# A change to a kernel

A Trainium2 kernel in Tile. Each change is traced through the code before it is run; then its result is given, and at the end why.

## The inputs

From the reference program:

~~~python
D_MODEL = 1024
BATCH = 1
SEQ = 256
DEPTH = 2
PL_DIM = 256
EPS = 1e-6
A_WIDTH = 512
A_GROUPS = 8
CONV_W = 3
SB_HEADS = 8
SB_HEAD_DIM = 64
SB_WIDTH = SB_HEADS * SB_HEAD_DIM
Q_BLOCK = 128
IN_EVEN = 3 * A_WIDTH + 3 * SB_WIDTH
MIX_EVEN = A_WIDTH + SB_WIDTH
C_WIDTH = 2048
C_GROUPS = 8
C_GROUP_DIM = C_WIDTH // C_GROUPS
CHUNK = 128
N_GROUPS = 4
EXP_PER_GROUP = 8
N_EXPERTS = N_GROUPS * EXP_PER_GROUP
TOP_K = 2
D_EXPERT = 256
N_EVEN = (DEPTH + 1) // 2
N_ODD = DEPTH // 2
kernel_name = "hybrid_conv_stickbreak_gmlp_hmoe"
_drawn_inputs = setup_inputs
def setup_inputs(seed: int = 0) -> dict:
    key = jax.random.key(seed)
    ks = jax.random.split(key, 24)
    D = D_MODEL
    return {
        "x": _nrm(ks[0], (BATCH, SEQ, D), 1.0),
        "p": _nrm(ks[1], (DEPTH, BATCH, SEQ, PL_DIM), 1.0),
        "norm_mix": _gain(ks[2], (DEPTH, D)),
        "norm_ffn": _gain(ks[3], (DEPTH, D)),
        "norm_pl": _gain(ks[4], (DEPTH, D)),
        "final_norm": _gain(ks[5], (D,)),
        "w_in_even": _nrm(ks[6], (N_EVEN, D, IN_EVEN), D ** -0.5),
        "conv_w_even": _nrm(ks[7], (N_EVEN, CONV_W, A_WIDTH), CONV_W ** -0.5),
        "w_out_even": _nrm(ks[8], (N_EVEN, MIX_EVEN, D), MIX_EVEN ** -0.5),
        "w_in_odd": _nrm(ks[9], (N_ODD, D, 2 * C_WIDTH), D ** -0.5),
        "g_v_odd": _gain(ks[10], (N_ODD, C_WIDTH)),
        "w_s_odd": _nrm(ks[11], (N_ODD, C_GROUPS, CHUNK, CHUNK), CHUNK ** -0.5),
        "b_s_odd": 1.0 + _nrm(ks[12], (N_ODD, C_GROUPS, CHUNK), 0.02),
        "w_out_odd": _nrm(ks[13], (N_ODD, C_WIDTH, D), C_WIDTH ** -0.5),
        "router_c": _nrm(ks[14], (DEPTH, D, N_GROUPS), D ** -0.5),
        "router_c_b": _nrm(ks[15], (DEPTH, N_GROUPS), 0.01),
        "router_f": _nrm(ks[16], (DEPTH, D, N_EXPERTS), D ** -0.5),
        "router_f_b": _nrm(ks[17], (DEPTH, N_EXPERTS), 0.01),
        "moe_w1": _nrm(ks[18], (DEPTH, N_EXPERTS, D, D_EXPERT), D ** -0.5),
        "moe_w3": _nrm(ks[19], (DEPTH, N_EXPERTS, D, D_EXPERT), D ** -0.5),
        "moe_w2": _nrm(ks[20], (DEPTH, N_EXPERTS, D_EXPERT, D), D_EXPERT ** -0.5),
        "w_pe": _nrm(ks[21], (DEPTH, PL_DIM, D), PL_DIM ** -0.5),
        "w_pg": _nrm(ks[22], (DEPTH, D, D), D ** -0.5),
    }
def setup_inputs(seed=0):
    import zlib
    import numpy as np
    out = dict(_drawn_inputs(seed))
    spreads = {}
    factors = {'norm_pl': 34.405,
     'final_norm': 7.271,
     'g_v_odd': 25.588,
     'b_s_odd': 17.959,
     'router_c_b': 24.66,
     'router_f_b': 3.669}
    for name, (base, spread) in spreads.items():
        noise = np.random.default_rng([zlib.crc32(name.encode()), seed]).standard_normal(out[name].shape)
        drawn = base * np.exp(spread * noise) if base else spread * noise
        out[name] = __import__('jax').numpy.asarray(drawn.astype(out[name].dtype))
    for name, factor in factors.items():
        out[name] = (out[name] * factor).astype(out[name].dtype)
    return out
~~~

## The kernel

This version passes the check below. Parts that the changes do not touch are left out, as marked.

~~~python
from contextlib import ExitStack
import concourse.bass as bass
import concourse.tile as tile
from concourse import mybir
from concourse.bass import ds
F32 = mybir.dt.float32
F32R = mybir.dt.float32r
BF16 = mybir.dt.bfloat16
I32 = mybir.dt.int32
AF = mybir.ActivationFunctionType
ALU = mybir.AluOpType
AX = mybir.AxisListType
P = 128
T = 256
D = 1024
KD = 8
EPS = 1e-6
NG = 4
EPG = 8
NQ = 8
CAP = 32
NE = 32
DE = 256
HEADS = 8
NEG = -1.0e30
BUFS = 25
SPARE = 1
HOLD = (9, 2, 9, 8, 8, 6, 8, 2)
MOE_HOLD = (1, 5, 10, 6, 1, 1, 0)
UP_PIECES = 2
DOWN_PIECES = 2
MIX_PIECES = 1
AHEAD = 2
OVER_AT = 5
REST_AT = 3
WARM = 28
GAP_WARM = 40
PE_AT = 4
ALIGN = 64
FFN_C, PL_C, MIX_C, NCOL = 28, 44, 60, 68
EVEN_ENG = "aadaad"
def body(tc, x, p, norm_mix, norm_ffn, norm_pl, final_norm,
# ... lines 43 to 49 left out
    cp = ctx.enter_context(tc.tile_pool(name="cp", bufs=1))
    rawp = ctx.enter_context(tc.tile_pool(name="rawp", bufs=BUFS))
    ap_ = ctx.enter_context(tc.tile_pool(name="actp", bufs=2))
    sp_ = ctx.enter_context(tc.tile_pool(name="smallp", bufs=2))
    pp = ctx.enter_context(tc.tile_pool(name="pp", bufs=2, space=bass.MemoryType.PSUM))
    def f(a):
        return a.bitcast(F32)
    def psum(name, tag="mm", dt=F32):
        n = 1024 if tag == "y" else 512
        return pp.tile([P, n], dt, name=name, tag=tag)
    def big(name, shape, dt=F32):
        return rawp.tile(shape, dt, name=name, tag="raw")
# ... lines 62 to 64 left out
    def carve(name, *widths):
        t, o, views = big(name, [P, 2048]), 0, []
        for w in widths:
            views.append(t[:, o:o + w])
            o += w
        return views
    def act(name, shape, dt=F32):
        tag = act_tag.get(name, name)
        return ap_.tile(shape, dt, name=name, tag=tag, bufs=2 if tag in twice else 1)
    pairs = ("gts", "ss", "rstd", "msq")
    def small(name, shape, dt=F32):
        return sp_.tile(shape, dt, name=name, tag=name, bufs=2 if name in pairs else 1)
    loads, units = [], []
    pos = {"load": 0, "split": 0, "take": 0, "hold": HOLD[0]}
    raws = {}
    done = {}
    def add_unit(srcs, eng="a", pieces=None, col=None):
        loads.append(srcs)
        width = sum(src.shape[1] * src.shape[2] for src, _ in srcs)
        units.append((width, eng, pieces or max(MIX_PIECES, len(srcs)), col))
    def emit_loads():
        while (pos["load"] < len(loads)
               and len(raws) + 2 * len(done) + 1 + SPARE + pos["hold"] <= BUFS):
            i = pos["load"]
            raw = rawp.tile([P, 2048], F32, name="raw", tag="raw")
            for src, o in loads[i]:
                a, b = src.shape[1], src.shape[2]
                nc.sync.dma_start(raw[:, o:o + a * b].rearrange("p (a b) -> p a b", b=b), src)
            raws[i] = raw
            pos["load"] += 1
    def split_pieces(i, apart=False):
        width, eng, pieces, col = units[i]
        wh = rawp.tile([P, 2048], F32R, name="wh", tag="raw")
        wl = rawp.tile([P, 2048], F32R, name="wl", tag="raw")
        raw = raws.pop(i)
        done[i] = (wh, wl)
        def hi(j):
            c = slice(j * width // pieces, (j + 1) * width // pieces)
            if col is not None:
                nc.scalar.activation(wh[:, c], raw[:, c], AF.Copy, scale=cols[:, col + j:col + j + 1])
            elif eng == "a":
                nc.scalar.copy(wh[:, c], raw[:, c])
            else:
                nc.vector.tensor_copy(wh[:, c], raw[:, c])
        def lo(j):
            c = slice(j * width // pieces, (j + 1) * width // pieces)
            if col is not None:
                nc.vector.scalar_tensor_tensor(wl[:, c], raw[:, c], cols[:, col + j:col + j + 1],
                                               f(wh[:, c]), op0=ALU.mult, op1=ALU.subtract)
            else:
                nc.vector.tensor_tensor(wl[:, c], raw[:, c], f(wh[:, c]), op=ALU.subtract)
        def piece(j):
            hi(j)
            lo(j)
        if apart:
            return [(lambda j=j: hi(j), lambda j=j: lo(j)) for j in range(pieces)]
        return [lambda j=j: piece(j) for j in range(pieces)]
    def ahead(n=None, between=None):
# ... lines 123 to 133 left out
        if between is not None:
            between()
    def take(b, defer=False, keep=False):
        i = pos["take"]
        ahead(1 if defer else AHEAD + 1)
        pos["take"] += 1
        if not keep:
            for j in [j for j in done if j < i]:
                done.pop(j)
            emit_loads()
        return [w[:, 0:units[i][0]].rearrange("p (a b) -> p a b", b=b) for w in done[i]]
    def take_raw(n, b):
        first = pos["take"]
        pos["take"] += n
        pos["split"] = max(pos["split"], pos["take"])
        for j in [j for j in done if j < first]:
            done.pop(j)
        return first, [raws[first + i].rearrange("p (a b) -> p a b", b=b) for i in range(n)]
    def drop_raw(first, n):
        for i in range(first, first + n):
            raws.pop(i)
        emit_loads()
    def col_chunk(w, c0, parts=1, **kw):
        v = w[:, c0:c0 + 256].rearrange("(k p) n -> p k n", p=P)
        n = KD // parts
        add_unit([(v[:, i * n:(i + 1) * n, :], i * n * 256) for i in range(parts)],
                 **kw)
    def row_chunks(w, c0, col=None):
        v = w[:, c0:c0 + 512].rearrange("(k p) n -> p k n", p=P)
        for k0 in (0, 4):
            add_unit([(v[:, k0:k0 + 4, :], 0)], pieces=None if col is None else 4,
                     col=None if col is None else col + k0)
    def out_chunk(w, kt, **kw):
        add_unit([(w.rearrange("(k p) n -> p k n", p=P)[:, kt:kt + 2, :], 0)], **kw)
    def pe_unit(li):
        add_unit([(w_pe[li].rearrange("(p j) n -> p j n", j=2), 0)], pieces=2)
    def moe_units(li):
        def four(w, q, k):
            for e in range(4 * q, 4 * q + 4):
                add_unit([(w[li, e].rearrange("(p k) n -> p k n", k=k), 0)], None)
        for q in range(NQ):
            four(moe_w1, q, KD)
            if q > 0:
                four(moe_w2, q - 1, 2)
            if q == PE_AT:
                pe_unit(li)
            four(moe_w3, q, KD)
        four(moe_w2, NQ - 1, 2)
# ... lines 182 to 189 left out
    EVEN_ORDER = [4, 0, 6, 2]
    for i, kt in enumerate(EVEN_ORDER):
        out_chunk(wo, kt)
    def layer_units(li):
        moe_units(li)
        for c0 in (0, 512):
            row_chunks(w_pg[li], c0, PL_C + 8 * li)
# ... lines 197 to 206 left out
    def mm3(ps, xs, ws, start, stop, between=None):
        n = len(xs)
        seq = ([(x[0], w[0]) for x, w in zip(xs, ws)] + [(x[1], w[0]) for x, w in zip(xs, ws)]
               + [(x[0], w[1]) for x, w in zip(xs, ws)])
        for i, (x, w) in enumerate(seq):
            nc.tensor.matmul(ps, x, w, start=start and i == 0, stop=stop and i == 3 * n - 1)
            if i == 2 * n - 1 and between is not None:
                between()
    h = cp.tile([P, 2, D], F32, name="h")
# ... lines 216 to 221 left out
    ones_b = cp.tile([P, P], BF16, name="ones_b")
    nc.vector.memset(ones_b, 1.0)
    mhalf = cp.tile([P, 2], F32, name="mhalf")
# ... lines 225 to 231 left out
    ident = cp.tile([P, P], F32, name="ident")
    nc.vector.tensor_scalar(ident, jp, 0.0, None, op0=ALU.is_equal)
    ident_b = cp.tile([P, P], BF16, name="ident_b")
    nc.vector.tensor_copy(ident_b, ident)
    negmask = cp.tile([P, P], BF16, name="negmask")
    nc.vector.tensor_scalar(negmask, jp, 0.0, NEG, op0=ALU.is_le, op1=ALU.mult)
    upper_b = cp.tile([P, P], BF16, name="upper_b")
    nc.vector.tensor_scalar(upper_b, jp, 0.0, None, op0=ALU.is_gt)
    slots = cp.tile([P, CAP], F32, name="slots")
    nc.gpsimd.iota(slots, pattern=[[1, CAP]], base=-1000, channel_multiplier=0,
                   allow_small_or_imprecise_dtypes=True)
    own = cp.tile([P, 2, EPG], F32, name="own")
# ... lines 244 to 248 left out
    thr = cp.tile([P, 8, 8], F32, name="thr")
# ... lines 250 to 255 left out
    gffn = cp.tile([P, 2, KD], F32, name="gffn")
    nc.gpsimd.dma_start(gffn, norm_ffn.rearrange("l (p k) -> p l k", k=KD))
    cp.tile([P, ALIGN // 4], F32, name="pad")
    nc.gpsimd.dma_start(rows[0:12, :], conv_w_even[0].rearrange("i (j c) -> (i j) c", c=P))
    nc.gpsimd.dma_start(rows[12:28, :], g_v_odd[0].rearrange("(j c) -> j c", c=P))
    gcols = cp.tile([P, 8], F32, name="gcols")
    cols = cp.tile([P, NCOL], F32, name="cols")
    conv_c, gv_c = 0, 12
    def make_cols(dst, src, n, warm=0):
        tpc = psum("tpc", "tp")
        for _ in range(warm):
            nc.tensor.matmul(tpc[:, 128:256], ones_b, ones_b, start=True, stop=True)
        nc.tensor.transpose(tpc[:, 0:n], src, ident[0:n, 0:n])
        nc.vector.tensor_copy(dst, tpc[:, 0:n])
    def router_operands(li):
        wr = cp.tile([P, KD, 36], F32, name=f"wr{li}", tag="wr")
        nc.gpsimd.dma_start(wr[:, :, 0:NG], router_c[li].rearrange("(k p) n -> p k n", p=P))
        nc.gpsimd.dma_start(wr[:, :, NG:36], router_f[li].rearrange("(k p) n -> p k n", p=P))
        br = cp.tile([P, 36], F32, name=f"br{li}", tag="br", bufs=2)
        nc.gpsimd.dma_start(br[:, 0:NG], router_c_b[li:li + 1, :].to_broadcast([P, NG]))
        nc.gpsimd.dma_start(br[:, NG:36], router_f_b[li:li + 1, :].to_broadcast([P, NE]))
        return wr, br
    class Norm:
        def __init__(self):
            self.ss = small("ss", [P, 2, 2])
            self.r = None
        def square(self, tt, n):
            c = slice(n * 512, (n + 1) * 512)
            junk = act("junk", [P, 512], BF16)
            nc.scalar.activation(junk, h[:, tt, c], AF.Square, scale=1.0 / 32.0,
                                 accum_out=self.ss[:, tt, n:n + 1])
        def rstd(self, tts=(0, 1)):
            if self.r is None:
                self.r = small("rstd", [P, 2])
            s = slice(tts[0], tts[-1] + 1)
            rstd_of(self.r[:, s], self.ss[:, s, 0], self.ss[:, s, 1])
            return self.r
        def rows(self):
            ps = psum("rb", "tp")
            for tt in range(2):
                nc.tensor.transpose(ps[:, tt * P:(tt + 1) * P],
                                    self.r[:, tt:tt + 1].to_broadcast([P, P]), ident)
            rb = act("rbc", [P, T])
            nc.vector.tensor_copy(rb, ps[:, 0:T])
            return rb
    def rstd_of(r, a, b):
        e = small("msq", [P, 2])[:, 0:a.shape[1]]
        nc.vector.scalar_tensor_tensor(e, a, EPS, b, op0=ALU.add, op1=ALU.add)
        nc.gpsimd.tensor_tensor(r, e, mhalf[:, 0:a.shape[1]], op=ALU.pow)
    def turned(tt, n):
        tp = psum("tp", "tp")
        for j in range(4):
            k = 4 * n + j
            nc.tensor.transpose(tp[:, j * P:(j + 1) * P], h[:, tt, k * P:(k + 1) * P], ident)
        return tp.rearrange("p (k t) -> p k t", t=P)
    def turn(tt, n, hi, lo, col=None):
        tv = turned(tt, n)
        dh = hi[:, 4 * n:4 * n + 4, tt * P:(tt + 1) * P]
        if col is not None:
            xt = big("xt", [P, 4, P])
            g = cols[:, col + 4 * n:col + 4 * n + 4].unsqueeze(2).to_broadcast([P, 4, P])
            nc.vector.tensor_tensor(xt, tv, g, op=ALU.mult)
            tv = xt
        nc.scalar.copy(dh, tv)
        dl = lo[:, 4 * n:4 * n + 4, tt * P:(tt + 1) * P]
        def low():
            nc.vector.tensor_tensor(dl, tv, f(dh), op=ALU.subtract)
        return low
    def proj_cols(xH, xL, first=False):
        wh, wl = take(256)
        ps = psum("pc")
# ... lines 327 to 340 left out
        return ps.rearrange("p (c t) -> p c t", t=T)
    def proj_rows(xH, xL, tag="mm", hook=None, mid=None):
        pss = [psum("pr", tag)[:, 0:512] for _ in range(2)]
        for i in range(2):
            ahead()
            wh, wl = take(512, True)
            for tt in range(2):
                rows_part(pss[tt], xH, xL, wh, wl, i, tt, slice(0, 512),
                          hook if i == 0 and tt == 1 else None)
                if i == 0 and tt == 0 and mid is not None:
                    mid()
        return pss
    def rows_part(ps, xH, xL, wh, wl, i, tt, c, between=None):
        s = slice(tt * P, (tt + 1) * P)
        mm3(ps, [(xH[:, 4 * i + k, s], xL[:, 4 * i + k, s]) for k in range(4)],
            [(wh[:, k, c], wl[:, k, c]) for k in range(4)], i == 0, i == 1, between)
    def out_acc(ps, ys, first, last, after=None, more=0):
        ahead(1 if last else AHEAD + 1 + more)
        wh, wl = take(D, True)
        for n in range(2):
            c = slice(n * 512, (n + 1) * 512)
            for tt in range(2):
                s = slice(tt * P, (tt + 1) * P)
                mm3(ps[tt][:, c], [(yH[:, s], yL[:, s]) for yH, yL in ys],
                    [(wh[:, j, c], wl[:, j, c]) for j in range(2)], first, last)
                if after is not None:
                    after(tt, n)
    def add_h(ps, tt, n):
        c = slice(n * 512, (n + 1) * 512)
        nc.vector.tensor_tensor(h[:, tt, c], h[:, tt, c], ps, op=ALU.add)
    def turn_plain(tt, n, hT):
        tv = turned(tt, n)
        nc.scalar.copy(hT[:, 4 * n:4 * n + 4, tt * P:(tt + 1) * P], tv)
    hk = h.rearrange("t a (p k) -> t a k p", k=KD)
    def finish_mixer(li, ops, ys, nxt, wr):
        pos["hold"] = MOE_HOLD[0]
        g = cols[:, FFN_C + 8 * li:FFN_C + 8 * li + 8].unsqueeze(2).to_broadcast([P, KD, 36])
# ... lines 378 to 380 left out
        def logits(tt, n):
            for k in range(4 * n, 4 * n + 4):
                nc.tensor.matmul(lps[:, tt * 64:tt * 64 + 36], hT[:, k, tt * P:(tt + 1) * P],
                                 wr[:, k, :], start=(tt == 0 and k == 0), stop=True,
                                 skip_group_check=True)
        def after(tt, n):
            add_h(ops[tt][:, n * 512:(n + 1) * 512], tt, n)
            if n == 0 or tt == 0:
                nxt.square(tt, n)
            if (tt, n) == (0, 1):
                turn_plain(0, 0, hT)
                turn_plain(1, 0, hT)
# ... lines 393 to 402 left out
        for tt in range(2):
# ... lines 404 to 411 left out
    def bt(a):
        return a.unsqueeze(1).to_broadcast([P, 2, T])
    def even_mixer(norm, late_loads):
        xH = big("xTH", [P, KD, T], F32R)
        xL = big("xTL", [P, KD, T], F32R)
# ... lines 417 to 420 left out
        for tt in range(2):
# ... lines 422 to 424 left out
        first = split_pieces(0, apart=True)
        pos["split"] = 1
        def view(a):
            return a.rearrange("p (a t) -> p a t", t=P)
# ... lines 429 to 449 left out
        ps = proj_cols(xH, xL, first=True)
# ... lines 451 to 454 left out
        ps = proj_cols(xH, xL)
# ... lines 456 to 466 left out
        for tt in range(2):
# ... lines 468 to 471 left out
        sx = [rawp.tile([P, 2048], F32R, name="spx", tag="raw") for _ in range(2)]
# ... lines 473 to 475 left out
        def att_z(hp):
            z = pp.tile([P, 2, 512], F32, name="z", tag="y")
# ... lines 478 to 507 left out
        def att_sum(hp):
            z = zs[hp]
            for i in range(2):
                for x in xs[hp]:
                    nc.tensor.matmul(z[:, i, 0:384], negtri, x[:, i], start=False, stop=True,
                                     skip_group_check=True)
                for x in xs[hp]:
                    nc.tensor.matmul(z[:, i, 128:256], negones, x[:, i, 256:384], start=False,
                                     stop=True, skip_group_check=True)
            nc.scalar.activation(sps[hp], z[:, :, 0:384], AF.Exp)
        def att_av(hp):
            aT = sps[hp]
            yb = psum("yb", "tp")[:, 0:T]
            for tt, c in ((0, slice(0, T)), (1, slice(P, T))):
                for i in range(2):
                    vs = slice(hp * P + i * 64, hp * P + (i + 1) * 64)
                    nc.tensor.matmul(yb[i * 64:(i + 1) * 64, c], v[:, tt, vs],
                                     aT[:, i, c.start + 128 * tt:c.stop + 128 * tt],
                                     start=(tt == 0), stop=True, skip_group_check=tt == 1)
            nc.scalar.copy(yH[:, 4 + hp, :], yb)
            nc.vector.tensor_tensor(yL[:, 4 + hp, :], yb, f(yH[:, 4 + hp, :]), op=ALU.subtract)
        def conv(gps, i):
            nc.vector.tensor_tensor(zc, gps, hs, op=ALU.mult)
            acc = hs
# ... lines 532 to 541 left out
            return acc
        def conv_out(bps, acc, i):
            nc.vector.tensor_tensor(acc, bps, acc, op=ALU.mult)
            nc.scalar.copy(yH[:, 2 * i:2 * i + 2, :], acc)
            nc.vector.tensor_tensor(yL[:, 2 * i:2 * i + 2, :], acc, f(yH[:, 2 * i:2 * i + 2, :]),
                                    op=ALU.subtract)
# ... lines 548 to 566 left out
        nxt = Norm()
# ... lines 568 to 573 left out
        return nxt, lps, xc
    def odd_mixer(norm, xH, xL, w_sT, b_bc, make_w_sT, wr, hook):
        rb = None
        pos["hold"] = HOLD[6]
# ... lines 578 to 596 left out
        def proj_u(n):
            ups = proj_cols(xH, xL)
            u, gt = ug[:, n % 2, 0], ug[:, n % 2, 1]
            nc.vector.tensor_tensor(u, ups, bt(rb), op=ALU.mult)
            nc.scalar.activation(u, u, AF.Gelu_apprx_tanh)
            return u, gt
# ... lines 603 to 635 left out
        nxt = Norm()
# ... lines 637 to 652 left out
    def turn_p(ptok):
        pHL = big("pHL", [P, 2, 2, T], F32R)
        pH, pL = pHL[:, 0], pHL[:, 1]
        for tt in range(2):
            tp = psum("tp", "tp")
            for k in range(2):
                nc.tensor.transpose(tp[:, k * P:(k + 1) * P], ptok[:, tt, k::2], ident)
            tv = tp[:, 0:256].rearrange("p (k t) -> p k t", t=P)
            dh = pH[:, :, tt * P:(tt + 1) * P]
            nc.scalar.copy(dh, tv)
            nc.vector.tensor_tensor(pL[:, :, tt * P:(tt + 1) * P], tv, f(dh), op=ALU.subtract)
        return pH, pL
    def embed(pT, wpe, pe, n, tt):
        pH, pL = pT
        wh, wl = wpe
        s = slice(tt * P, (tt + 1) * P)
        ps = psum("peps", "tp")
        mm3(ps, [(pH[:, j, s], pL[:, j, s]) for j in range(2)],
            [(wh[:, j, n * 512:(n + 1) * 512], wl[:, j, n * 512:(n + 1) * 512])
             for j in range(2)], True, True)
        nc.scalar.copy(pe[:, tt, n * 512:(n + 1) * 512], ps)
    def moe(li, norm, lps, xc, br):
        r = norm.r
        lg = small("lg", [P, 2, 36])
        def bc(a, n):
            return a.unsqueeze(2).to_broadcast([P, 2, n])
        def rank_in(vals, n, tagp):
            d = act(tagp + "d", [P, 2, n, n])
            nc.vector.tensor_tensor(d, vals.unsqueeze(2).to_broadcast([P, 2, n, n]),
                                    vals.unsqueeze(3).to_broadcast([P, 2, n, n]), op=ALU.subtract)
            nc.vector.tensor_tensor(d, d, thr[:, 0:n, 0:n].unsqueeze(1).to_broadcast([P, 2, n, n]),
                                    op=ALU.is_gt)
            rk = small(tagp + "r", [P, 2, n])
            nc.vector.tensor_reduce(rk, d, axis=AX.X, op=ALU.add)
            return rk
        def by_expert(a, b):
            return (a.unsqueeze(2).to_broadcast([P, 2, NG, EPG]),
                    b.unsqueeze(3).to_broadcast([P, 2, NG, EPG]))
        rps = psum("rps", "mm")
        for tt in range(2):
# ... lines 693 to 695 left out
        G = small("G", [P, 2, NG])
# ... lines 697 to 704 left out
        for tt in range(2):
            nc.vector.scalar_tensor_tensor(Mb[:, tt], rk[:, tt].unsqueeze(1).to_broadcast([P, NG, EPG]),
                                           1.5, G[:, tt].unsqueeze(2).to_broadcast([P, NG, EPG]),
                                           op0=ALU.is_lt, op1=ALU.mult)
        Mf = Mb.rearrange("p a g e -> p a (g e)")
        for tt in range(2):
            o = rps[:, NE * tt:NE * tt + NE]
            for a in range(tt + 1):
                nc.tensor.matmul(o, ones_b if a < tt else upper_b, Mf[:, a, :],
                                 start=(tt == 0), stop=True, skip_group_check=True)
        for a in range(2):
            nc.tensor.matmul(rps[:, 64:64 + NE], ones_b, Mf[:, a, :], start=False,
                             stop=True, skip_group_check=True)
        rank = rps[:, 0:64].rearrange("p (a e) -> p a e", a=2)
        place = small("place", [P, 2, NE])
        nc.vector.scalar_tensor_tensor(place, Mf, -1000.0, rank, op0=ALU.mult, op1=ALU.add)
        S, xg = {}, {}
        def select(g):
            S[g] = act("S", [P, 2, EPG, CAP])
            for tt in range(2):
                nc.vector.tensor_tensor(
                    S[g][:, tt], place[:, tt, g * EPG:(g + 1) * EPG].unsqueeze(2).to_broadcast(
                        [P, EPG, CAP]),
                    slots.unsqueeze(1).to_broadcast([P, EPG, CAP]), op=ALU.is_equal)
            S[g] = S[g].rearrange("p a e s -> p a (e s)")
        def gather(g, k0, n, tag, c0=0, c1=256):
            if k0 == 0 and c0 == 0:
                xg[g] = big("xg", [P, KD, 256])
            m = c1 - c0
            src = xc if g == 0 and c0 == 0 else hk
            ps = psum("gat", tag)[:, 0:n * m].rearrange("p (k t) -> p k t", t=m)
            for tt in range(2):
                for k in range(n):
                    nc.tensor.matmul(ps[:, k], src[:, tt, k0 + k, :], S[g][:, tt, c0:c1],
                                     start=(tt == 0 and k * m % 512 == 0), stop=True,
                                     skip_group_check=True)
            nc.vector.tensor_tensor(xg[g][:, k0:k0 + n, c0:c1], ps,
                                    gffn[:, li, k0:k0 + n].unsqueeze(2).to_broadcast([P, n, m]),
                                    op=ALU.mult)
        select(0)
# ... lines 745 to 747 left out
        emit_loads()
        mc, m1 = small("mc", [P, 2]), small("m1", [P, 2])
        nc.vector.tensor_reduce(mc, lc, axis=AX.X, op=ALU.max)
        nc.vector.tensor_reduce(m1, lsel, axis=AX.X, op=ALU.max)
        ec = small("ec", [P, 2, NG])
        nc.vector.tensor_tensor(ec, lc, bc(mc, NG), op=ALU.subtract)
        nc.scalar.activation(ec, ec, AF.Exp)
        nc.vector.tensor_tensor(lsel, lsel, bc(m1, EPG), op=ALU.subtract)
        nc.scalar.activation(lsel, lsel, AF.Exp)
        nc.scalar.activation(small("warm", [P, 1]), mhalf[:, 0:1], AF.Silu)
        nc.vector.scalar_tensor_tensor(lsel, rk, 1.5, lsel, op0=ALU.is_lt, op1=ALU.mult)
        zf = small("zf", [P, 2])
        nc.vector.tensor_reduce(zf, lsel, axis=AX.X, op=ALU.add)
        zc = small("zcs", [P, 2])
        nc.vector.tensor_reduce(zc, ec, axis=AX.X, op=ALU.add)
        nc.vector.tensor_tensor(zf, zf, zc, op=ALU.mult)
        rz = small("rz", [P, 2])
        nc.vector.reciprocal(rz, zf)
        nc.vector.tensor_tensor(rz, rz, r, op=ALU.mult)
        nc.vector.tensor_tensor(lsel, lsel, bc(rz, EPG), op=ALU.mult)
        comb = cp.tile([P, 2, NG, EPG + 1], F32, name="comb", tag="comb")
        nc.vector.tensor_tensor(comb[:, :, :, 0:EPG], *by_expert(lsel, G), op=ALU.mult)
        nc.vector.tensor_copy(comb[:, :, :, EPG], bc(r, NG))
        over = cp.tile([P, 2, NE], F32, name="over", tag="over")
        for tt in range(2):
            nc.vector.scalar_tensor_tensor(
                over[:, tt].rearrange("p (g e) -> p g e", e=EPG),
                rank[:, tt].rearrange("p (g e) -> p g e", e=EPG), float(CAP),
                comb[:, tt, :, 0:EPG], op0=ALU.is_ge, op1=ALU.mult)
        cmi = small("cmi", [P, NE + 1], I32)
        nc.vector.tensor_copy(cmi[:, 0:NE], rps[:, 64:64 + NE])
        cmax = small("cmax", [P, 1])
        nc.vector.tensor_reduce(cmax, rps[:, 64:64 + NE], axis=AX.X, op=ALU.max)
        nc.vector.tensor_copy(cmi[:, NE:NE + 1], cmax)
        def up(w, q, ws, by):
            ps = psum("hps", "mm")[:, 0:DE]
            first, ts = ws
            x = xg[q // 2]
            for e0 in range(0, 4, by):
                for k in range(KD):
                    for e in range(e0, e0 + by):
                        c = (q % 2) * P + e * CAP
                        nc.tensor.matmul(ps[e * CAP:(e + 1) * CAP, :], x[:, k, c:c + CAP],
                                         ts[e][:, k, :], start=(k == 0), stop=(k == KD - 1))
                drop_raw(first + e0, by)
            return ps
        def places(q):
            c = slice((q % 2) * P, (q % 2 + 1) * P)
            s = S[q // 2]
            ps = psum("sl", "tp")
            for tt in range(2):
                nc.tensor.matmul(ps[:, 0:EPG + 1], s[:, tt, c], comb[:, tt, q // 2, :],
                                 start=(tt == 0), stop=(tt == 1))
            for tt in range(2):
                nc.tensor.transpose(ps[:, 128 + tt * P:128 + (tt + 1) * P], s[:, tt, c], ident)
            gt = small("gts", [P, 2])
            nc.vector.tensor_copy(gt[:, 1:2], ps[:, EPG:EPG + 1])
            nc.vector.scalar_tensor_tensor(small("gjunk", [P, EPG]), ps[:, 0:EPG], 1.0,
                                           own[:, q % 2, :], op0=ALU.mult, op1=ALU.mult,
                                           accum_out=gt[:, 0:1])
            st = act("ST", [P, T], F32R)
            nc.scalar.copy(st, ps[:, 128:128 + T])
            return gt, st
        def silu(ps, gt):
            sl = act("sl", [P, DE])
            nc.scalar.activation(sl, ps, AF.Silu, scale=gt[:, 1:2])
            return sl
        def hidden(sl, ps):
            he = act("he", [P, DE])
            nc.vector.tensor_tensor(he, sl, ps, op=ALU.mult)
            return he
        def turn_hidden(he, gs=None):
            tp = psum("htp", "tp")
            for j in range(2):
                nc.tensor.transpose(tp[:, j * P:(j + 1) * P], he[:, j::2], ident)
            if gs is None:
                gs = act("gHL", [P, 2, P])
            nc.scalar.copy(gs, tp[:, 0:256].rearrange("p (j t) -> p j t", t=P))
            return gs
        def down(gs, after=None):
            pss = []
            first, ts = take_raw(4, D)
            for n in range(2):
                c = slice(n * 512, (n + 1) * 512)
                ps = psum("yps", "mm")
                pss.append(ps)
                for j in range(2):
                    for e in range(4):
                        s = slice(e * CAP, (e + 1) * CAP)
                        nc.tensor.matmul(ps[s, :], gs[:, j, s], ts[e][:, j, c], start=(j == 0),
                                         stop=(j == 1))
                if after is not None:
                    after(ps, n)
            drop_raw(first, 4)
            return pss
        def weigh(ps, gt, n, o):
            c = slice(n * 512, (n + 1) * 512)
            nc.scalar.activation(o[:, 0, c], ps, AF.Copy, scale=gt[:, 0:1])
            nc.vector.scalar_tensor_tensor(o[:, 1, c], ps, gt[:, 0:1], f(o[:, 0, c]), op0=ALU.mult,
                                           op1=ALU.subtract)
        def scatter(q, st, o, tt, n):
            s = slice(tt * P, (tt + 1) * P)
            c = slice(n * 512, (n + 1) * 512)
            ps = acc[tt][:, c]
            nc.tensor.matmul(ps, st[:, s], o[:, 0, c], start=(q == 0), stop=False,
                             skip_group_check=True)
            nc.tensor.matmul(ps, st[:, s], o[:, 1, c], start=False, stop=True,
                             skip_group_check=True)
        def overflow():
            cnt = nc.values_load(cmi[0:1, NE:NE + 1], min_val=0, max_val=T)
            with tc.If(cnt > CAP):
                xT = big("xov", [P, KD, T])
                tmp = big("tov", [P, 8, DE])
                for k in range(KD):
                    ps = psum("xop", "tp")[:, 0:T]
                    for tt in range(2):
                        nc.tensor.transpose(ps[:, tt * P:(tt + 1) * P], hk[:, tt, k, :], ident)
                    nc.scalar.activation(xT[:, k, :], ps, AF.Copy,
                                         scale=gffn[:, li, k:k + 1])
                with tc.For_i(0, NE, 1) as ei:
                    def whole(w, k):
                        t = rawp.tile([P, 2048], F32, name="wo", tag="raw")
                        t = t.rearrange("p (a b) -> p a b", a=k)
                        nc.sync.dma_start(t, w[li, ds(ei, 1)].rearrange(
                            "o (p k) n -> p (o k) n", k=k))
                        return t
                    w1, w3, w2 = whole(moe_w1, KD), whole(moe_w3, KD), whole(moe_w2, 2)
                    for tt in range(2):
                        hp = psum("hps", "mm")
                        for i, wt in enumerate((w1, w3)):
                            for k in range(KD):
                                nc.tensor.matmul(hp[:, i * DE:(i + 1) * DE],
                                                 xT[:, k, tt * P:(tt + 1) * P], wt[:, k, :],
                                                 start=(k == 0), stop=(k == KD - 1))
                        sl, he = tmp[:, 4 * tt], tmp[:, 4 * tt + 1]
                        nc.scalar.activation(sl, hp[:, 0:DE], AF.Silu, scale=r[:, tt:tt + 1])
                        nc.vector.scalar_tensor_tensor(he, sl, over[:, tt, ds(ei, 1)],
                                                       hp[:, DE:2 * DE], op0=ALU.mult,
                                                       op1=ALU.mult)
                        gT = turn_hidden(he, tmp[:, 4 * tt + 2].rearrange("p (j t) -> p j t", j=2))
                        for n in range(2):
                            c = slice(n * 512, (n + 1) * 512)
                            yp = psum("yop", "tp")
                            for j in range(2):
                                nc.tensor.matmul(yp, gT[:, j, :], w2[:, j, c], start=(j == 0),
                                                 stop=(j == 1))
                            add_h(yp, tt, n)
        extra = []
        acc = []
        def pop():
            if extra:
                extra.pop(0)()
        def down_out(q, gs, pl):
            pss = down(gs)
            if q == 0:
                acc.extend(psum("acc", "y") for _ in range(2))
            o = big("o", [P, 2, D], F32R)
            for n in range(2):
                weigh(pss[n], pl[0], n, o)
                for tt in range(2):
                    extra.append(lambda tt=tt, n=n: scatter(q, pl[1], o, tt, n))
        pos["hold"] = MOE_HOLD[4]
        pl, gs = {}, None
        for q in range(NQ):
            p1 = up(1, q, take_raw(4, DE), 4)
            if q == PE_AT - 1:
                pos["hold"] = MOE_HOLD[1]
                ptok = load_p(li)
            pl[q] = places(q)
            sl = silu(p1, pl[q][0])
            if q > 0:
                gs = turn_hidden(he)
                down_out(q - 1, gs, pl.pop(q - 1))
            if q == PE_AT:
                pe = big("pe", [P, 2, D])
                pT = turn_p(ptok)
                wpe = take(D, True)
                for n in range(2):
                    for tt in range(2):
                        extra.append(lambda n=n, tt=tt: embed(pT, wpe, pe, n, tt))
            p3 = up(3, q, take_raw(4, DE), 4)
            he = hidden(sl, p3)
            if q == 0:
                gather(0, 0, 4, "y", P, 2 * P)
                gather(0, 4, 4, "y", P, 2 * P)
            while extra:
                pop()
            if q % 2 == 1 and q // 2 < NG - 1:
                select(q // 2 + 1)
                for k0 in range(0, KD, 2):
                    gather(q // 2 + 1, k0, 2, "tp")
            if q == OVER_AT:
                pos["hold"] = MOE_HOLD[2]
            if q == OVER_AT + 1:
                overflow()
                pos["hold"] = MOE_HOLD[3]
                emit_loads()
        pos["hold"] = HOLD[2]
        gs = turn_hidden(he)
        oF = big("oF", [P, D])
        gt, st = pl.pop(NQ - 1)
        st = f(st)
        nxt = Norm()
        first = []
        def after(ps, n):
            c = slice(n * 512, (n + 1) * 512)
            nc.scalar.activation(oF[:, c], ps, AF.Copy, scale=gt[:, 0:1])
            if n == 0:
                first.extend(split_pieces(pos["split"], apart=True))
                pos["split"] += 1
            for j in (2 * n, 2 * n + 1):
                first[j][0]()
                if n == 0:
                    first[j][1]()
        def sums(tt, n):
            ps = acc[tt][:, n * 512:(n + 1) * 512]
            nc.tensor.matmul(ps, st[:, tt * P:(tt + 1) * P], oF[:, n * 512:(n + 1) * 512],
                             start=False, stop=True, skip_group_check=True)
            return ps
        down(gs, after)
        xH = big("xTH", [P, KD, T], F32R)
        xL = big("xTL", [P, KD, T], F32R)
        pss = [sums(0, 0), sums(1, 0)]
        add_h(pss[0], 0, 0)
        nxt.square(0, 0)
        add_h(pss[1], 1, 0)
        low0 = turn(0, 0, xH, xL)
        pss.append(sums(0, 1))
        low1 = turn(1, 0, xH, xL)
        nxt.square(1, 0)
        low0()
        first[2][1]()
        first[3][1]()
        low1()
        def rest():
            pss.append(sums(1, 1))
            for tt in range(2):
                add_h(pss[2 + tt], tt, 1)
                nxt.square(tt, 1)
            nxt.rstd()
            acc.clear()
            pss.clear()
        return pe, nxt, xH, xL, rest
    def per_layer(norm, pe, xH, xL, rest, turn_next=None):
        nxt = Norm()
        if turn_next is None:
            hg = big("hg", [P, 2, D])
            g = big("grow", [P, D])
            nc.gpsimd.dma_start(g, final_norm.unsqueeze(0).to_broadcast([P, D]))
        def hook0():
            for t in range(2):
                turn(t, 1, xH, xL)()
        def hook1():
            if turn_next is not None:
                for t in range(2):
                    turn_next(t, 0)
        def sigmoid(ps, tt, gt):
            nc.scalar.activation(gt, ps, AF.Sigmoid, scale=r[:, tt:tt + 1])
            return gt
        def gated(gt, tt, c):
            nc.vector.tensor_tensor(gt, gt, pe[:, tt, c], op=ALU.mult)
            nc.vector.tensor_tensor(h[:, tt, c], h[:, tt, c], gt, op=ALU.add)
        def quarters(pss, n, piece=None):
            gts = carve("gts", 512, 512)
            sigmoid(pss[0], 0, gts[0])
            if piece is not None:
                piece[0]()
            sigmoid(pss[1], 1, gts[1])
            for tt in range(2):
                c = slice(n * 512, (n + 1) * 512)
                gated(gts[tt], tt, c)
                if turn_next is None:
                    nc.vector.tensor_tensor(hg[:, tt, c], h[:, tt, c], g[:, c], op=ALU.mult)
                nxt.square(tt, n)
            if piece is not None:
                piece[1]()
        pss = proj_rows(xH, xL, "mm", hook=hook0, mid=rest)
        r = norm.r
        nc.scalar.activation(small("warm", [P, 1]), mhalf[:, 0:1], AF.Sigmoid)
        if turn_next is not None:
            quarters(pss, 0)
            pss = proj_rows(xH, xL, "y", hook=hook1)
            (piece,) = split_pieces(pos["split"], apart=True)
            pos["split"] += 1
            quarters(pss, 1, piece)
            return nxt
        ahead()
        quarters(pss, 0)
        ws = [take(512, True), take(512, True, keep=True)]
        sq = small("ss3", [P, 3])
        rr = small("rfin", [P, 2])
        cs = [(0, 0, 512), (1, 0, 256), (1, 256, 512)]
        pss = []
        for j, (tt, c0, c1) in enumerate(cs):
            pss.append(psum("pr", ("y", "y", "mm")[j])[:, 0:c1 - c0])
            for i in range(2):
                rows_part(pss[j], xH, xL, *ws[i], i, tt, slice(c0, c1))
        gts = carve("gts", 512, 256, 256)
        sigmoid(pss[0], 0, gts[0])
        sigmoid(pss[1], 1, gts[1])
        def scale(tt, c, act):
            c = slice(*c)
            if act:
                nc.scalar.activation(hg[:, tt, c], hg[:, tt, c], AF.Copy,
                                     scale=rr[:, tt:tt + 1])
            else:
                nc.vector.tensor_scalar(hg[:, tt, c], hg[:, tt, c], rr[:, tt:tt + 1], None,
                                        op0=ALU.mult)
        def send(tt):
            nc.sync.dma_start(out[0, tt * P:(tt + 1) * P, :], hg[:, tt])
        for j, (tt, c0, c1) in enumerate(cs):
            o = slice(512 + c0, 512 + c1)
            gated(gts[j], tt, o)
            if j == 2:
                scale(0, (0, D), True)
                send(0)
            junk = act("junk", [P, 512], BF16)
            nc.scalar.activation(junk[:, 0:c1 - c0], h[:, tt, o], AF.Square, scale=1.0 / 32.0,
                                 accum_out=sq[:, j:j + 1])
            nc.vector.tensor_tensor(hg[:, tt, o], h[:, tt, o], g[:, o], op=ALU.mult)
            if j == 1:
                sigmoid(pss[2], 1, gts[2])
                rstd_of(rr[:, 0:1], nxt.ss[:, 0, 0:1], sq[:, 0:1])
                nc.vector.tensor_tensor(sq[:, 1:2], sq[:, 1:2], nxt.ss[:, 1, 0:1], op=ALU.add)
        rstd_of(rr[:, 1:2], sq[:, 1:2], sq[:, 2:3])
        scale(1, (0, 384), True)
        scale(1, (384, D), False)
        send(1)
        return None
    def load_p(li):
        t = big("ptok", [P, 2, 256])
        nc.gpsimd.dma_start(t, p[li, 0].rearrange("(a t) d -> t a d", t=P))
        return t
    late = {}
    def late_loads():
        late["r"] = router_operands(0)
# ... lines 1084 to 1086 left out
    def turn_next(tt, n):
        if not xT:
            xT["h"] = big("xTH1", [P, KD, T], F32R)
            xT["l"] = big("xTL1", [P, KD, T], F32R)
        turn(tt, n, xT["h"], xT["l"], MIX_C)()
# ... lines 1092 to 1099 left out
    def make_w_sT():
        causal = act("causal", [P, P])
        nc.vector.tensor_tensor(causal, upper_b, ident, op=ALU.add)
        for g0 in (0, 4):
            tp = psum("wtp", "tp")
            for k in range(4):
                nc.tensor.transpose(tp[:, k * P:(k + 1) * P], w_raw[:, g0 + k, :], ident)
            nc.vector.tensor_tensor(w_sT[:, g0:g0 + 4, :], tp.rearrange("p (k t) -> p k t", t=P),
                                    causal.unsqueeze(1).to_broadcast([P, 4, P]), op=ALU.mult)
    def hook():
        for t in range(2):
            turn_next(t, 1)
# ... lines 1112 to 1115 left out
_INS = ['x', 'p', 'norm_mix', 'norm_ffn', 'norm_pl', 'final_norm', 'w_in_even', 'conv_w_even',
        'w_out_even', 'w_in_odd', 'g_v_odd', 'w_s_odd', 'b_s_odd', 'w_out_odd', 'router_c',
        'router_c_b', 'router_f', 'router_f_b', 'moe_w1', 'moe_w3', 'moe_w2', 'w_pe', 'w_pg']
def kernel(**inputs):
# ... lines 1120 to 1125 left out
    for name in _INS:
        a = np.ascontiguousarray(inputs[name])
        arrays[f"in_{name}_dram"] = a
        args.append(nc.dram_tensor(f"in_{name}_dram", a.shape, mybir.dt.from_np(a.dtype),
                                   kind="ExternalInput").ap())
    args.append(nc.dram_tensor("out_0_dram", (1, T, D), F32, kind="ExternalOutput").ap())
# ... lines 1132 to 1136 left out
~~~

## The check

Each version is built for the chip and then run in the instruction-level simulator with its race detector on. The run must end, and the outputs must be finite and agree with the reference within bounds. A version can fail by a data race, a semaphore race, a deadlock, NaN or inf, wrong values, a read of memory that it has not written, or a refusal by the build. The simulator fills memory that was never written with NaN and refuses most reads of bytes that still belong to an earlier tile. Tile gives a tile its slot at its first write; tiles of one tag take their slots in the order in which the code first writes them, while other ready work may be reordered; a deadlock over slots is found when the kernel is built. The race detector takes semaphore waits and drains, with what follows from them, as order. Queue order serves between TensorE's matmuls and transposes, except in the row-tile case below; on another engine it does not order a compute instruction's write after an earlier compute instruction's read, whatever the distance. It also counts as data races, when nothing orders them, two engines on one PSUM bank and 32-partition quadrant, reads included; two matmuls from different row tiles of one tiling mode into one bank and quadrant; and two Pool instructions in which different Q7 cores both read or both write the same 16 partitions, the cores being counted from each operand's start partition. A wait on an engine's compute instruction covers its earlier compute instructions. Most reads of SBUF or PSUM bytes last written under another tensor's name are refused, padding included.

## Change 1, to the kernel above

~~~diff
--- before.py
+++ after.py
@@ -806,7 +806,10 @@
                                            own[:, q % 2, :], op0=ALU.mult, op1=ALU.mult,
                                            accum_out=gt[:, 0:1])
             st = act("ST", [P, T], F32R)
-            nc.scalar.copy(st, ps[:, 128:128 + T])
+            if q < NQ - 1:
+                nc.scalar.copy(st, ps[:, 128:128 + T])
+            else:
+                nc.scalar.activation(f(st), ps[:, 128:128 + T], AF.Copy, scale=gt[:, 0:1])
             return gt, st
         def silu(ps, gt):
             sl = act("sl", [P, DE])
@@ -824,7 +827,7 @@
                 gs = act("gHL", [P, 2, P])
             nc.scalar.copy(gs, tp[:, 0:256].rearrange("p (j t) -> p j t", t=P))
             return gs
-        def down(gs, after=None):
+        def down(gs):
             pss = []
             first, ts = take_raw(4, D)
             for n in range(2):
@@ -836,8 +839,6 @@
                         s = slice(e * CAP, (e + 1) * CAP)
                         nc.tensor.matmul(ps[s, :], gs[:, j, s], ts[e][:, j, c], start=(j == 0),
                                          stop=(j == 1))
-                if after is not None:
-                    after(ps, n)
             drop_raw(first, 4)
             return pss
         def weigh(ps, gt, n, o):
@@ -945,40 +946,50 @@
         pos["hold"] = HOLD[2]
         gs = turn_hidden(he)
         oF = big("oF", [P, D])
-        gt, st = pl.pop(NQ - 1)
-        st = f(st)
+        st = f(pl.pop(NQ - 1)[1])
         nxt = Norm()
-        first = []
-        def after(ps, n):
-            c = slice(n * 512, (n + 1) * 512)
-            nc.scalar.activation(oF[:, c], ps, AF.Copy, scale=gt[:, 0:1])
-            if n == 0:
-                first.extend(split_pieces(pos["split"], apart=True))
-                pos["split"] += 1
-            for j in (2 * n, 2 * n + 1):
-                first[j][0]()
-                if n == 0:
-                    first[j][1]()
+        fourth, ts = take_raw(4, D)
+        for e in range(4):
+            s = slice(e * CAP, (e + 1) * CAP)
+            ps = psum("yps", "mm")[:, 0:256]
+            for j in range(2):
+                for i in range(4):
+                    nc.tensor.matmul(ps[i * CAP:(i + 1) * CAP, :], gs[:, j, s],
+                                     ts[e][:, j, i * 256:(i + 1) * 256], start=(j == 0),
+                                     stop=(j == 1))
+            for i in range(4):
+                dst, src = oF[s, i * 256:(i + 1) * 256], ps[i * CAP:(i + 1) * CAP, :]
+                if i % 2 == 0:
+                    nc.scalar.copy(dst, src)
+                else:
+                    nc.vector.tensor_copy(dst, src)
+        drop_raw(fourth, 4)
         def sums(tt, n):
             ps = acc[tt][:, n * 512:(n + 1) * 512]
             nc.tensor.matmul(ps, st[:, tt * P:(tt + 1) * P], oF[:, n * 512:(n + 1) * 512],
                              start=False, stop=True, skip_group_check=True)
             return ps
-        down(gs, after)
+        first = split_pieces(pos["split"], apart=True)
+        pos["split"] += 1
         xH = big("xTH", [P, KD, T], F32R)
         xL = big("xTL", [P, KD, T], F32R)
         pss = [sums(0, 0), sums(1, 0)]
         add_h(pss[0], 0, 0)
-        nxt.square(0, 0)
+        first[0][0]()
+        first[1][0]()
+        low0 = turn(0, 0, xH, xL)
         add_h(pss[1], 1, 0)
-        low0 = turn(0, 0, xH, xL)
         pss.append(sums(0, 1))
+        low0()
+        first[2][0]()
+        first[3][0]()
         low1 = turn(1, 0, xH, xL)
-        nxt.square(1, 0)
-        low0()
-        first[2][1]()
-        first[3][1]()
-        low1()
+        for j in range(4):
+            first[j][1]()
+            if j == 1:
+                low1()
+        for tt in range(2):
+            nxt.square(tt, 0)
         def rest():
             pss.append(sums(1, 1))
             for tt in range(2):
~~~

### Trace

1. Hunks in order.
- `places`: for q = 7 the copy into `st` becomes an activation scaled by `gt[:, 0:1]`, written through `f(st)`; reads PSUM "sl" (tag "tp").
- `down`: the `after` parameter and its call go.
- Tail: `down(gs, after)` is replaced by a loop over e with four "mm" PSUM tiles `[P, 0:256]`, 8 matmuls each, and copies into `oF` alternating ScalarE and VectorE; `split_pieces` moves behind `drop_raw` (tag "raw").
- Tail order: `first[j]` pieces, `turn`, `low0`, `low1`, `add_h`, `nxt.square` are reordered.

2. Gate moved into `st`. `st` holds the transpose of `s[:, tt, c]`: partition = slot (128 = 4 experts × 32), column = token. `gt[:, 0:1]` comes from the matmul with `s[:, tt, c]` stationary, so it is also per slot. `sums` computes Σ_slot st[slot, t]·oF[slot, d]. Each st entry is 0 or 1, so gate·st is exact and the sum matches the old one up to fp32 rounding. `gt[:, 0:1]` is written by the VectorE `accum_out` just above; Tile adds that wait. The write goes through the F32 view, so the gate is not rounded to float32r, and for q = 7 the only reader is `sums` through `f(...)`: `scatter` runs for q−1 ≤ 6. The arithmetic holds.

3. `down` callers. `down_out` calls `down(gs)`, with no second argument, and the tail call is gone. No stale use remains.

4. New matmuls by hand. `gs` is [P, 2, P]: partition = hidden index pair, column = slot. e = 0: `s` = 0:32; j = 0 writes `ps[0:32]`, `ps[32:64]`, `ps[64:96]`, `ps[96:128]` from `ts[0][:, 0, 0:256]`, `256:512`, `512:768`, `768:1024`, all `start=True`; j = 1 adds. e = 3: `s` = 96:128, `ts[3]`. Does one start clear another group's bits? The Trainium skill, PSUM — Partial Sum Buffer, gives the zero region as the bank × the quadrants written, and calls groups in different quadrants independent. Each i has its own quadrant. K = 128 for every matmul, so these are column tiles of one row tile, and the row-tile rule is not touched. N = 256 fits a bank. `ts[e]` is [P, 2, 1024] from `take_raw(4, D)`; slices are in bounds.

5. Partition-shifted copies. `dst = oF[s, i*256:...]` starts at partition 32e, `src` at 32i. e = 0, i = 1: VectorE reads PSUM 32:64 and writes SBUF 0:32; e = 1, i = 0: ScalarE reads 0:32 and writes 32:64; e = 3, i = 2: ScalarE reads 64:96 and writes 96:128. Is this legal? All starts are multiples of 32 with 32 active partitions. The Trainium skill, VectorE: DVE Perf Modes, models each operand with its own start quadrant and names a refusal only for differing start partitions among the SBUF inputs of two-input instructions. These copies have one input, in PSUM. That supports the VectorE case; for a ScalarE input-to-output shift the Trainium skill does not say. This stays as residual risk.

6. Coverage of `oF`. 4 e × 4 i blocks of 32 × 256 cover 128 × 1024 once each. `oF[slot of e, i*256 + x]` = Σ_j gs[:, j, slot]·w2_e[:, j, i*256 + x], the ungated value. `sums(0,0)` reads columns 0:512 on all partitions (i = 0, 1 of every e); all are written earlier in code under the name `oF`.

7. PSUM collisions. Within one `ps`, ScalarE reads quadrants 0 and 2, VectorE quadrants 1 and 3: different quadrants, which the check does not count. Against TensorE: the copy of i = 0 reads quadrant 0 and depends on the j = 1, i = 0 matmul; later matmuls of that tile write quadrants 1 to 3. Tile also serializes same-bank pairs of two engines within one tensor. Reuse: "mm" has 2 slots, so e = 2 takes e = 0's bank only after its release, which depends on all four copies.

8. "mm" slots. Earlier holder: `p3` of q = 7, last read by `hidden`, before `gs` exists. e = 0 and e = 1 take the two slots, e = 2 waits for e = 0's copies, which need only their matmuls and `oF`'s slot. Then `proj_rows` takes two, as before. The chain has no cycle.

9. "tp" slots and engine order in the tail. `turn(0,0)` holds a slot until `low0`, which now precedes `turn(1,0)`, so pressure is lower than before, when both were live. VectorE: `add_h(0,0)`, `add_h(1,0)`, `low0`, lo0, lo1, `low1`, lo2, lo3. ScalarE: hi0, hi1, `dh` copy, hi2, hi3, `dh` copy, two squares. Each lo follows its hi in code, each `turn(tt,0)` follows its `add_h`. `sums(0,1)` writes the second bank of `acc[0]` while `add_h` reads the first. All four hi and four lo pieces are emitted (`pieces=4` with `col` set). Both squares of n = 0 come before `rest()` calls `nxt.rstd()`. `h[:, tt, 0:512]` is not rewritten between `add_h` and the square.

10. "raw" budget, `BUFS = 25`. Before: `wh`, `wl` were made inside `after` at n = 0, so at `drop_raw` the guard `len(raws) + 2 * len(done) + 1 + SPARE + hold <= 25` saw one raw fewer and one `done` entry more, a net +1. Now `drop_raw(fourth, 4)` runs before the split. With `hold` = 9 the guard admits loads while raws ≤ 14 (`done` was emptied by `take_raw`), ending at 15 raws; before, raws ≤ 12, ending at 13 plus `wh`, `wl` and the raw being split: 16. Now the split adds `wh`, `wl` to 15 raws, the split one among them: 17. One more slot is live.

11. Does that slot fit? Other live "raw" tiles: `oF`, `pe`, `xH`, `xL`; `xg[3]` ended at `up(3, 7)`, `o` at the scatters of q = 6. Total 17 + 4 = 21 of 25. After the split raws is 14 and `done` 1, so the guard reads 14 + 2 + 11 = 27 and loads stop until it recovers. Later additions: split pairs (each +2, then −1 when its raw is consumed), `hg`, `g`, `gts`, or `xTH1`, `xTL1`, `xt`; `oF` leaves after `rest()`. How many splits run ahead is decided in `ahead`, whose lines are left out. The excess is one slot and disappears at the next admitted load. In layer 1 only four `w_pg` units remain, so nothing extra is loaded.

12. Weighing. No certain fault was found. Values, coverage, bank use and slot chains close on printed lines. The riskiest new access is `nc.scalar.copy(dst, src)` with shifted partitions, which stays on 32-aligned quadrants through `ps[i * CAP:(i + 1) * CAP, :]` and `oF[s, ...]` with `CAP = 32`; a build refusal there is the first possible failure, a slot deadlock from the extra load of step 10 the second. The version is expected to pass.

Verdict before the run: it passes the check (chance of passing: 77 in 100).

### Result

The version passed the check. It also gave the right result on a Trainium2 chip.

## Why change 1 passed

A near version failed with a data race:

~~~text
PsumBankConflict: PSUM bank conflict (core 0): PE WRITE(acc_1555) and the earlier PE WRITE(acc_1555) both use PSUM bank 4, partitions 0-31, and nothing orders them: the earlier instruction is PE instruction #1786 and engine PE is only synchronized with PE instructions through #1776. PSUM collision: two Tensor Engine matmuls from different row tiles (stationary operands at SBUF partitions 32 and 0, tiling mode 32x128) write the same PSUM bank quadrant (partitions 0-127 and 0-127) without ordering. The PE array runs different row tiles of one tiling mode concurrently; on trn2 this is NRT error 1004 (PSUM_COLLISION) at 4 or more fp32 columns per matmul and silently wrong sums at 1-2 columns.
[cut]
~~~

From that version to this one (the hunks that bear on the fault; 3 others are left out):

~~~diff
--- before.py
+++ after.py
@@ -946,72 +946,42 @@
         pos["hold"] = HOLD[2]
         gs = turn_hidden(he)
-        oS = big("oS", [P, 2, 4, T])
-        oF, sts = oS[:, 0], oS[:, 1]
-        gr = small("gr", [P, 4])
-        gps = psum("sl", "tp")
-        for tt in range(2):
-            nc.vector.tensor_copy(
-                oF[:, 2 * tt:2 * tt + 2, :].rearrange("p a (b i s) -> p (a b) i s", b=2, s=CAP),
-                S[NG - 1][:, tt, P:2 * P].rearrange("p (e s) -> p e s", s=CAP).unsqueeze(
-                    2).to_broadcast([P, 4, 4, CAP]))
-        for e in range(4):
-            reps = [oF[:, 2 * tt + e // 2, (e % 2) * P:(e % 2 + 1) * P] for tt in range(2)]
-            for tt in range(2):
-                nc.tensor.matmul(gps[:, 4 * e:4 * e + 4], reps[tt], comb[:, tt, NG - 1, 4:8],
-                                 start=(e == 0 and tt == 0), stop=True, skip_group_check=True)
-            if e % 2 == 0:
-                tps = psum("stp", "mm")
-            for tt in range(2):
-                o = (e % 2) * T + tt * P
-                nc.tensor.transpose(tps[:, o:o + P], reps[tt], ident)
-            if e % 2 == 1:
-                nc.scalar.copy(sts[:, e - 1:e + 1, :], tps.rearrange("p (e t) -> p e t", t=T))
-        nc.vector.tensor_copy(gr, gps[:, 0:16:5])
+        oF = big("oF", [P, D])
+        st = f(pl.pop(NQ - 1)[1])
         nxt = Norm()
         fourth, ts = take_raw(4, D)
-        def out_of(e):
+        for e in range(4):
+            s = slice(e * CAP, (e + 1) * CAP)
             ps = psum("yps", "mm")[:, 0:256]
             for j in range(2):
                 for i in range(4):
-                    nc.tensor.matmul(ps[i * CAP:(i + 1) * CAP, :], gs[:, j, e * CAP:(e + 1) * CAP],
+                    nc.tensor.matmul(ps[i * CAP:(i + 1) * CAP, :], gs[:, j, s],
                                      ts[e][:, j, i * 256:(i + 1) * 256], start=(j == 0),
                                      stop=(j == 1))
-            nc.scalar.activation(oF[:, e], ps, AF.Copy, scale=gr[:, e:e + 1])
-        def onto(e, tt, i):
-            r = slice(i * CAP, (i + 1) * CAP)
-            nc.tensor.matmul(acc[tt][:, i * 256:(i + 1) * 256], sts[r, e, tt * P:(tt + 1) * P],
-                             oF[r, e, :], start=False, stop=True, skip_group_check=True,
-                             tile_position=(i * CAP, 0))
-        every = [(0, 0), (1, 1), (0, 2), (1, 3), (1, 0), (0, 1), (1, 2), (0, 3)]
-        out_of(0)
-        out_of(1)
-        for tt, i in every:
-            onto(0, tt, i)
-        out_of(2)
-        for tt, i in every:
-            onto(1, tt, i)
-        out_of(3)
-        for e in (2, 3):
-            for tt, i in ((0, 0), (1, 1), (0, 1), (1, 0)):
-                onto(e, tt, i)
+            for i in range(4):
+                dst, src = oF[s, i * 256:(i + 1) * 256], ps[i * CAP:(i + 1) * CAP, :]
+                if i % 2 == 0:
+                    nc.scalar.copy(dst, src)
+                else:
+                    nc.vector.tensor_copy(dst, src)
         drop_raw(fourth, 4)
+        def sums(tt, n):
+            ps = acc[tt][:, n * 512:(n + 1) * 512]
+            nc.tensor.matmul(ps, st[:, tt * P:(tt + 1) * P], oF[:, n * 512:(n + 1) * 512],
+                             start=False, stop=True, skip_group_check=True)
+            return ps
         first = split_pieces(pos["split"], apart=True)
         pos["split"] += 1
         xH = big("xTH", [P, KD, T], F32R)
         xL = big("xTL", [P, KD, T], F32R)
-        def second(tt):
-            for e in (2, 3):
-                for i in (2, 3):
-                    onto(e, tt, i)
-            return acc[tt][:, 512:1024]
-        for tt in range(2):
-            add_h(acc[tt][:, 0:512], tt, 0)
+        pss = [sums(0, 0), sums(1, 0)]
+        add_h(pss[0], 0, 0)
         first[0][0]()
         first[1][0]()
         low0 = turn(0, 0, xH, xL)
+        add_h(pss[1], 1, 0)
+        pss.append(sums(0, 1))
+        low0()
         first[2][0]()
         first[3][0]()
-        pss = [second(0)]
-        low0()
         low1 = turn(1, 0, xH, xL)
         for j in range(4):
~~~

The weakest place is the last scatter into `acc`. This version keeps it as one full-height matmul per bank: `nc.tensor.matmul(ps, st[:, tt * P:(tt + 1) * P], oF[:, n * 512:(n + 1) * 512], ...)` in `sums`, both operands on all 128 partitions, so there is a single row tile. The copies `oF[s, i * 256:(i + 1) * 256]` from `ps[i * CAP:(i + 1) * CAP, :]` make that possible: 4 × 4 blocks of 32 × 256 fill `oF` slot-major.

The near version skipped those copies and issued `onto(e, tt, i)` with `sts[r, ...]` and `tile_position=(i * CAP, 0)`: 32-row stationary operands, output on partitions 0-127. For one `tt`, i = 0 (columns 0:256) and i = 1 (256:512) share a 512-column bank. The message reports exactly this: stationary operands at partitions 32 and 0, mode 32x128, two writes of `acc_1555`. Which `onto` calls are #1786 and the later write is not named; likely an i = 1 write followed by an i = 0 write of `acc[1]`, the first such pair in `every`.

The rule, in the message and in the Trainium skill, PSUM — Partial Sum Buffer, alike: different row tiles of one tiling mode must not write one bank quadrant unordered. By the check's own rule, queue order does not serve here. The new down matmuls vary only the output quadrant, which are column tiles.

The trace in hindsight. The forecast was right. Steps 4 to 7 decided it: full-height operands, one quadrant per i, full coverage of `oF`. Step 4 applied the row-tile rule to the down matmuls only; `sums`, unchanged by the diff and replaced by the failing `onto` in the near version, was checked for values and banks but not named as the guard. Step 11 rested on `ahead`, whose lines are left out. Step 5 left the partition-shifted ScalarE copy open: the build accepted it and the chip gave the right result. The extra "raw" slot of step 10 (17 against 16) caused no deadlock at build.

To carry over. When a change splits matmuls into 32-wide tiles, check for each PSUM bank whether writes of one tiling mode into the same quadrant differ in the stationary operand's start partition (row tiles, which need an order beyond the queue) or the writes differ only in the output quadrant (column tiles, which may share the bank).
